# A change to a kernel

A Trainium2 kernel in raw Bass. Each change is traced through the code before it is run; then its result is given, and at the end why.

## The inputs

From the reference program:

~~~python
D_MODEL = 1024
BATCH = 1
SEQ = 256
DEPTH = 4
N_MIXERS = 3
SB_HEADS = 16
SB_HEAD_DIM = D_MODEL // SB_HEADS
SB_BLOCK = 128
SSD_EXPAND = 2
SSD_D_INNER = SSD_EXPAND * D_MODEL
SSD_HEAD_DIM = 64
SSD_HEADS = SSD_D_INNER // SSD_HEAD_DIM
SSD_GROUPS = 8
SSD_HPG = SSD_HEADS // SSD_GROUPS
SSD_STATE = 128
SSD_CONV = 4
SSD_CHUNK = 128
SSD_CONV_DIM = SSD_D_INNER + 2 * SSD_GROUPS * SSD_STATE
SSD_IN_DIM = SSD_D_INNER + SSD_CONV_DIM + SSD_HEADS
SSD_NORM_GROUP = SSD_D_INNER // SSD_GROUPS
SC_WIDTH = 3
D_FF = 2816
RMS_EPS = 1e-6
N_SB_LAYERS = (DEPTH + 2) // 3
N_SSD_LAYERS = (DEPTH + 1) // 3
N_SC_LAYERS = DEPTH // 3
kernel_name = "hybrid_sb_ssd_shortconv_macaron"
_drawn_inputs = setup_inputs
def setup_inputs(seed: int = 0) -> dict:
    key = jax.random.key(seed)
    ks = jax.random.split(key, 24)
    f32 = jnp.float32
    def wn(k, shape, fan_in):
        return jax.random.normal(k, shape, f32) * (fan_in ** -0.5)
    def gain(k, shape):
        return 1.0 + 0.01 * jax.random.normal(k, shape, f32)
    dt0 = jnp.exp(jax.random.uniform(ks[14], (N_SSD_LAYERS, SSD_HEADS), f32)
                  * (np.log(0.1) - np.log(0.001)) + np.log(0.001))
    dt_bias = dt0 + jnp.log(-jnp.expm1(-dt0))
    return {
        "x": jax.random.normal(ks[0], (BATCH, SEQ, D_MODEL), f32),
        "ffn1_norm": gain(ks[1], (DEPTH, D_MODEL)),
        "ffn1_w_gu": wn(ks[2], (DEPTH, D_MODEL, 2 * D_FF), D_MODEL),
        "ffn1_w_down": wn(ks[3], (DEPTH, D_FF, D_MODEL), D_FF),
        "mix_norm": gain(ks[4], (DEPTH, D_MODEL)),
        "ffn2_norm": gain(ks[5], (DEPTH, D_MODEL)),
        "ffn2_w_gu": wn(ks[6], (DEPTH, D_MODEL, 2 * D_FF), D_MODEL),
        "ffn2_w_down": wn(ks[7], (DEPTH, D_FF, D_MODEL), D_FF),
        "sb_w_qkv": wn(ks[8], (N_SB_LAYERS, D_MODEL, 3 * D_MODEL), D_MODEL),
        "sb_w_o": wn(ks[9], (N_SB_LAYERS, D_MODEL, D_MODEL), D_MODEL),
        "ssd_w_in": wn(ks[10], (N_SSD_LAYERS, D_MODEL, SSD_IN_DIM), D_MODEL),
        "ssd_conv_w": wn(ks[11], (N_SSD_LAYERS, SSD_CONV, SSD_CONV_DIM), SSD_CONV),
        "ssd_conv_b": 0.01 * jax.random.normal(ks[12], (N_SSD_LAYERS, SSD_CONV_DIM), f32),
        "ssd_dt_bias": dt_bias,
        "ssd_a_log": jnp.log(jax.random.uniform(ks[15], (N_SSD_LAYERS, SSD_HEADS), f32, 1.0, 16.0)),
        "ssd_d": gain(ks[16], (N_SSD_LAYERS, SSD_HEADS)),
        "ssd_norm": gain(ks[17], (N_SSD_LAYERS, SSD_D_INNER)),
        "ssd_w_out": wn(ks[18], (N_SSD_LAYERS, SSD_D_INNER, D_MODEL), SSD_D_INNER),
        "sc_w_in": wn(ks[19], (N_SC_LAYERS, D_MODEL, 3 * D_MODEL), D_MODEL),
        "sc_conv_w": wn(ks[20], (N_SC_LAYERS, SC_WIDTH, D_MODEL), SC_WIDTH),
        "sc_w_out": wn(ks[21], (N_SC_LAYERS, D_MODEL, D_MODEL), D_MODEL),
        "final_norm": gain(ks[22], (D_MODEL,)),
    }
def setup_inputs(seed=0):
    import zlib
    import numpy as np
    out = dict(_drawn_inputs(seed))
    spreads = {}
    factors = {'ffn1_norm': 5.483,
     'mix_norm': 2.973,
     'ffn2_norm': 7.427,
     'ssd_conv_b': 26.811,
     'ssd_d': 64.0,
     'ssd_norm': 56.256,
     'final_norm': 31.819}
    for name, (base, spread) in spreads.items():
        noise = np.random.default_rng([zlib.crc32(name.encode()), seed]).standard_normal(out[name].shape)
        drawn = base * np.exp(spread * noise) if base else spread * noise
        out[name] = __import__('jax').numpy.asarray(drawn.astype(out[name].dtype))
    for name, factor in factors.items():
        out[name] = (out[name] * factor).astype(out[name].dtype)
    return out
~~~

## The kernel

This version passes the check below. Parts that the changes do not touch are left out, as marked.

~~~python
from contextlib import ExitStack
import concourse.bass as bass
from concourse import mybir
F32 = mybir.dt.float32
F32R = mybir.dt.float32r
ACT = mybir.ActivationFunctionType
ALU = mybir.AluOpType
P = 128
SEQ, D, DFF = 256, 1024, 2816
HALVES = SEQ // P
KD = D // P
NB = D // 512
QUARTERS = NB * HALVES
EPS = 1e-6
HEADS, HEAD_DIM = 16, 64
HEADS_PER_J = 4
SSD_IN, SSD_INNER, SSD_G, SSD_HPG, SSD_P, SSD_N = 6176, 2048, 8, 4, 64, 128
SSD_HEADS = SSD_G * SSD_HPG
# ... lines 19 to 26 left out
UNITS = "PSHSPS"
DOWNS = (0, 2, 1, 2, 2, 1)
def unit_col(u):
    return sum(256 if kind == "H" else 512 for kind in UNITS[:u])
def down_parts(u):
    return 1 if UNITS[u] == "H" else 2
def ffn_order():
    order, turned, waiting = [], {}, []
    for u, kind in enumerate(UNITS):
# ... lines 36 to 38 left out
        lead, head = {"P": (1, 2), "H": (1, 2), "S": (2, 3)}[kind]
        if u:
            waiting += [(u - 1, f"D{j}") for j in range(down_parts(u - 1))]
        now, waiting = waiting[:DOWNS[u]], waiting[DOWNS[u]:]
# ... lines 43 to 48 stand in the diff
        else:
            order += now + own[head:]
    turned[u] = len(order) - 1
    return order + waiting + [(u, f"D{j}") for j in range(down_parts(u))], turned
FFN_ORDER, TURNED_AFTER = ffn_order()
N_UNITS, N_SUMS = len(UNITS), UNITS.count("S")
# ... lines 55 to 60 left out
PHASES = [("ffn", 0, 0), ("attention", 0, 0), ("ffn", 0, 1),
# ... lines 62 to 65 left out
def build_trunk(nc, x, ffn1_norm, ffn1_w_gu, ffn1_w_down, mix_norm, ffn2_norm, ffn2_w_gu,
# ... lines 67 to 69 left out
    base, total = [], 0
    for kind, _, _ in PHASES:
        base.append(total)
        total += BLOCKS[kind]
    base.append(total)
    n_phases = len(PHASES)
    def nth(kind, p):
        return sum(1 for k, _, _ in PHASES[:p] if k == kind)
# ... lines 78 to 84 stand in the diff
        return before(p, ssd=4 * SSD_G, conv=KD)
    def tap_base(p):
        return before(p, ssd=3 * 4 * SSD_G, conv=SC_W * KD)
# ... lines 88 to 90 left out
        return before(p, conv=KD)
    def mt_base(p):
        return before(p, attention=4, ssd=SSD_G, conv=KD)
    def mtp_base(p):
        return before(p, attention=4, ssd=SSD_G)
# ... lines 96 to 102 left out
    def rows(w, r0, nr, c0, nc_):
        return w[r0:r0 + nr * P, c0:c0 + nc_].rearrange("(k p) c -> p k c", p=P)
    def mixer_block(kind, index, i):
        if kind == "attention":
# ... lines 107 to 110 left out
            if i < 12:
                j, kh = divmod(i - 4, 2)
                return [(0, 256, 4, 512, rows(wqkv, 512 * kh, 4, 256 * j, 256)),
                        (256, 256, 4, 512, rows(wqkv, 512 * kh, 4, D + 256 * j, 256))]
            kh, n = divmod(i - 12, NB)
# ... lines 116 to 125 stand in the diff
                b0 = 2 * SSD_INNER
                return [(0, 256, 4, 512, rows(win, 512 * kh, 4, SSD_INNER + 256 * g, 256)),
                        (256, 128, 4, 512, rows(win, 512 * kh, 4, b0 + P * g, P)),
                        (384, 128, 4, 512, rows(win, 512 * kh, 4, b0 + SSD_G * SSD_N + P * g, P))]
            kq, n = divmod(i - 25, NB)
            return [(0, 512, 4, 512, rows(wout, 512 * kq, 4, 512 * n, 512))]
        win, wout = sc_w_in[index], sc_w_out[index]
        if i < 16:
            j, kh = divmod(i, 2)
            return [(P * s, P, 4, 3 * P, rows(win, 512 * kh, 4, D * c + P * j, P))
                    for s, c in enumerate((1, 2, 0))]
        kh, n = divmod(i - 16, NB)
        return [(0, 512, 4, 512, rows(wout, 512 * kh, 4, 512 * n, 512))]
# ... lines 139 to 145 stand in the diff
        kind, _, index = PHASES[p]
        if kind != "ffn":
            return len(mixer_block(kind, index, i))
# ... lines 149 to 163 left out
    for p, (kind, _, index) in enumerate(PHASES):
# ... lines 165 to 178 left out
    def sums_before(f, u):
        return N_SUMS * f + UNITS[:u].count("S")
# ... lines 181 to 183 left out
    with ctx:
        ctx.enter_context(nc.allow_non_contiguous_dma(reason="parameter rows"))
        def sb(name, shape, dt=F32):
            return ctx.enter_context(nc.sbuf_tensor(name, shape, dt))
        def sem(name):
            return ctx.enter_context(nc.semaphore(name))
# ... lines 190 to 193 left out
        xt_hi = sb("xt_hi", [P, KD, SEQ], F32R)
        xt_lo = sb("xt_lo", [P, KD, SEQ], F32R)
        mt_hi = sb("mt_hi", [P, 2 * KD, SEQ], F32R)
        mt_lo = sb("mt_lo", [P, 2 * KD, SEQ], F32R)
# ... lines 198 to 200 left out
        ident = sb("ident", [P, P])
# ... lines 202 to 209 left out
        rstd = sb("rstd", [P, 2])
        half_rstd = sb("half_rstd", [P, 2])
        rstd_diag = sb("rstd_diag", [P, HALVES, P])
        rstd_row = sb("rstd_row", [P, SEQ])
        neg_half = sb("neg_half", [P, 2])
        arena = sb("arena", [P, ARENA])
# ... lines 216 to 226 left out
        xg = area(QUARTERS * 512, True).rearrange("p (i c) -> p i c", i=QUARTERS)
        xn = area(HALVES * D).rearrange("p (h c) -> p h c", h=HALVES)
        squares = area(QUARTERS * 512).rearrange("p (i c) -> p i c", i=QUARTERS)
        sg, hid = squares[:, 0:2, :], squares[:, 2:4, :]
        p1 = area(512)
        p5 = area(512)
        p57 = area(512)
        p16 = area(512)
# ... lines 235 to 248 left out
        CH = 2 * SSD_HEADS
# ... lines 250 to 252 left out
        z_sb = area(HALVES * SSD_INNER).rearrange("p (h c) -> p h c", h=HALVES)
# ... lines 254 to 267 left out
        dt_bias_bc = sb("dt_bias_bc", [P, SSD_HEADS])
# ... lines 269 to 281 left out
        bank = [ctx.enter_context(nc.psum_tensor(f"bank{i}", [P, 512], F32)) for i in range(8)]
        up = bank[4:6]
        tb = bank[6:8]
# ... lines 285 to 289 left out
        block_used = sem("block_used")
# ... lines 291 to 300 left out
        acc_ready = sem("acc_ready")
        x_updated = sem("x_updated")
        sq_done = sem("sq_done")
# ... lines 304 to 310 stand in the diff
        xt_ps = sem("xt_ps")
        xg_done = sem("xg_done")
        xt_hi_done = sem("xt_hi_done")
        xt_lo_done = sem("xt_lo_done")
# ... lines 315 to 321 left out
        part_copied = sem("part_copied")
        part_summed = sem("part_summed")
# ... lines 324 to 343 left out
        dt_act, dt_dve = sem("dt_act"), sem("dt_dve")
# ... lines 345 to 347 left out
        zz_ps, zz_done = sem("zz_ps"), sem("zz_done")
# ... lines 349 to 360 left out
        def acc_wait(eng, p, i):
            kind = PHASES[p][0]
            if i == 3:
                eng.wait_ge(block_used, base[p + 1])
            elif kind == "ffn":
                eng.wait_ge(acc_ready, before(p, ffn=3, attention=2, ssd=2, conv=2) + i + 1)
            elif i == 1:
# ... lines 368 to 373 stand in the diff
            return first + KD * layer
        TAPS = N_NORM
        YNORM = N_NORM + N_TAP
# ... lines 377 to 379 left out
        def _(sp):
            def load_x(n):
                cols = slice(512 * n, 512 * (n + 1))
                sp.dma_start(x_res[:, :, cols], x[0].rearrange("(h p) c -> p h c", p=P)[:, :, cols]).then_inc(x_in[n], 16)
# ... lines 384 to 392 left out
            def load(m):
# ... lines 394 to 406 left out
                w_gu, w_down = ((ffn1_w_gu, ffn1_w_down), (ffn2_w_gu, ffn2_w_down))[index]
# ... lines 408 to 413 left out
                if name in ("H0", "H1"):
                    for half in range(2):
                        sp.dma_start(to[:, :, 256 * half:256 * (half + 1)],
                                     rows(w_gu[layer], 512 * int(name[1]), 4, DFF * half + unit_col(u), 256))\
# ... lines 418 to 424 stand in the diff
            load(0)
            load_x(1)
            load(1)
# ... lines 428 to 430 left out
            sp.dma_start(final_gain, final_norm.rearrange("(a d) -> a d", a=1).to_broadcast([P, D])).then_inc(gain_in, 16)
            for h in range(HALVES):
                for n in range(NB):
                    cols = slice(512 * n, 512 * (n + 1))
# ... lines 435 to 438 left out
        def _(pool):
            pool.memset(ident[:, :], 0.0).then_inc(const_zero, 1)
            pool.wait_ge(const_zero, 1)
            pool.affine_select(out=ident[:, :], in_=ident[:, :], compare_op=ALU.not_equal, fill=1.0,
                               base=0, pattern=[[-1, P]], channel_multiplier=1).then_inc(const_done, 1)
# ... lines 444 to 451 left out
            pool.affine_select(out=upper[:, :], in_=upper[:, :], compare_op=ALU.is_ge, fill=0.0,
                               base=0, pattern=[[1, P]], channel_multiplier=-1).then_inc(const_done, 1)
            pool.affine_select(out=neg_lower[:, :], in_=neg_lower[:, :], compare_op=ALU.is_ge, fill=0.0,
                               base=0, pattern=[[-1, P]], channel_multiplier=1).then_inc(const_done, 1)
            pool.affine_select(out=keep[:, :], in_=keep[:, :], compare_op=ALU.is_gt, fill=0.0,
                               base=0, pattern=[[1, P]], channel_multiplier=-1).then_inc(const_done, 1)
            pool.affine_select(out=bar[:, :], in_=bar[:, :], compare_op=ALU.is_gt, fill=-1e30,
                               base=0, pattern=[[1, P]], channel_multiplier=-1).then_inc(const_done, 1)
            pool.dma_start(dt_bias_bc[:, :], ssd_dt_bias.to_broadcast([P, SSD_HEADS])).then_inc(bc_in, 16)
            pool.dma_start(a_log_bc[:, :], ssd_a_log.to_broadcast([P, SSD_HEADS])).then_inc(bc_in, 16)
            pool.dma_start(d_bc[:, :], ssd_d.to_broadcast([P, SSD_HEADS])).then_inc(bc_in, 16)
            def root(mean, t, result, step_sem, first, done, scale):
                pool.tensor_scalar(t[:, 2:4], mean, scale, EPS, ALU.mult, ALU.add).then_inc(step_sem, 1)
                pool.wait_ge(step_sem, first)
                pool.tensor_tensor(result, t[:, 2:4], neg_half[:, :], ALU.pow).then_inc(done, 1)
            def phase_rstd(p):
                pool.wait_ge(sq_done, QUARTERS * (p + 1))
# ... lines 469 to 475 stand in the diff
                    pool.tensor_scalar(half_rstd[:, :], rstd[:, :], 0.5, None, ALU.mult).then_inc(half_done, 1)
                    return
                if rows_before(p) >= 1:
                    pool.wait_ge(row_ps, rows_before(p))
                for h in range(HALVES):
                    pool.tensor_scalar(rstd_diag[:, h, :], ident[:, :], rstd[:, h:h + 1], None,
                                       ALU.mult).then_inc(diag_done, 1)
            def weight_sums(p):
                _, layer, index = PHASES[p]
                w_gu = (ffn1_w_gu, ffn2_w_gu)[index][layer]
# ... lines 486 to 492 stand in the diff
                                   accum_op=ALU.add).then_inc(a3_in, 16)
                    pool.wait_ge(lo_done, base[p] + FFN_ORDER.index((u, "A1")) + 1)
                    pool.dma_start(stage[to][:, :].rearrange("p (k c) -> p k c", k=4), b22,
                                   accum_op=ALU.add).then_inc(a2_in, 16)
            for p in range(n_phases + 1):
                phase_rstd(p)
                if p < n_phases and PHASES[p][0] == "ffn":
                    weight_sums(p)
                if p < n_phases and PHASES[p][0] == "ssd":
# ... lines 502 to 507 stand in the diff
                    for q in range(4):
                        rows_ = seg_rows[16 * q:16 * (q + 1), :].rearrange("(a h) l -> a (h l)", a=1)
                        pool.dma_start(decay[:, q // 2, 4 * (q % 2):4 * (q % 2 + 1), :, :].rearrange("p g r l -> p (g r l)"),
                                       rows_.to_broadcast([P, 16 * P])).then_inc(seg_in[q], 16)
# ... lines 512 to 522 left out
        def _(act):
            def split(n):
                if n >= total:
                    return
                s, q, c = slot_of[n], n % SPLIT_SLOTS, block_columns(n)
                p = max(r for r in range(n_phases) if base[r] <= n)
                u, name = FFN_ORDER[n - base[p]] if PHASES[p][0] == "ffn" else (0, None)
                sums = sums_before(nth("ffn", p), u)
                if name in SUM_STEP:
                    act.wait_ge(w_summed, len(SUM_STEP) * sums + SUM_STEP[name])
                elif name == "A2":
                    act.wait_ge(a2_in, 16 * (sums + 1))
                elif name == "A3":
                    act.wait_ge(a3_in, 16 * (sums + 1))
                else:
                    act.wait_ge(stage_in[s], loaded[n])
                if n >= SPLIT_SLOTS:
                    act.wait_ge(block_used, n - SPLIT_SLOTS + 1)
                act.activation(w_hi[q][:, 0:c], stage[s][:, 0:c], ACT.Copy).then_inc(hi_done, 1)
            def entry(p):
                kind = PHASES[p][0] if p < n_phases else None
                def square(i):
# ... lines 545 to 547 left out
                    else:
                        act.wait_ge(x_updated, QUARTERS * (p - 1) + i + 1)
                    act.activation(squares[:, i, :], x_res[:, h, 512 * n:512 * (n + 1)], ACT.Square,
                                   accum_out=ss[:, i:i + 1]).then_inc(sq_done, 1)
# ... lines 552 to 570 stand in the diff
                    x_hi(1)
                    split(1)
                square(0)
# ... lines 574 to 581 left out
            def rstd_row_copy(p):
                act.wait_ge(row_ps, rows_before(p) + 1)
                act.activation(rstd_row[:, :], tb[1][:, 0:SEQ], ACT.Copy).then_inc(row_done, 1)
            def ffn(p):
                f, b0 = nth("ffn", p), base[p]
                def silu(u, i, cols, source):
                    if u == 0:
                        act.wait_ge(rstd_done, p + 1)
                    for h in range(HALVES):
                        if f + u >= 1:
                            act.wait_ge(gated, 2 * (N_UNITS * f + u))
                        act.wait_ge(block_used, b0 + i + 1)
# ... lines 594 to 600 stand in the diff
                    act.activation(to, from_[:, :], ACT.Copy).then_inc(part_copied, 1)
                def hidden_hi(u):
                    for b in range(down_parts(u)):
                        act.wait_ge(ht_ps, hidden_banks_before(f, u) + b + 1)
                        k = hidden_at(u) + 2 * b
                        act.activation(mt_hi[:, k:k + 2, :], tb[b][:, :].rearrange("p (j t) -> p j t", j=2),
                                       ACT.Copy).then_inc(ht_hi_done, 1)
# ... lines 608 to 612 left out
                def released(u, name, i):
# ... lines 614 to 619 left out
                    elif name == "A1":
                        part(p5, bank[5], i)
                    elif name == "A2":
                        part(p16, bank[4], i)
                    for v in range(N_UNITS):
# ... lines 625 to 636 stand in the diff
                        act.activation(par[:, N_NORM:], tb[0][:, 0:N_TAP + N_REST], ACT.Copy).then_inc(par_sb, 1)
                    if i >= 1:
                        released(*FFN_ORDER[i - 1], i - 1)
# ... lines 640 to 644 left out
            def attention(p):
# ... lines 646 to 674 left out
                for j in range(4):
                    split(b0 + 8 + 2 * j)
                    for m in range(HEADS_PER_J):
                        h = HEADS_PER_J * j + m
                        H = HEADS * a + h
# ... lines 680 to 695 left out
                o_hi(3)
                for i in (16, 17):
                    split(b0 + i)
# ... lines 699 to 704 stand in the diff
                def small_vectors():
                    act.wait_ge(cum2_ps, 1)
                    act.activation(acum_t[:, :], tb[0][0:CH, 0:P], ACT.Copy).then_inc(acum_t_done, 1)
                    act.activation(acum[:, :], tb[1][:, 0:CH], ACT.Copy).then_inc(dt_act, 1)
                    act.wait_ge(dt_act, 5)
                    act.activation(e_off[:, :], acum[:, SSD_HEADS:CH], ACT.Exp).then_inc(dt_act, 1)
                    act.wait_ge(dt_dve, 10)
                    act.activation(to_end[:, :], dts[:, 7, 0:SSD_HEADS], ACT.Exp).then_inc(dt_act, 1)
                act.wait_ge(dt_dve, 1)
                act.activation(dts[:, 1, :], dts[:, 0, :], ACT.Abs).then_inc(dt_act, 1)
                act.wait_ge(dt_act, 1)
                act.activation(dts[:, 2, :], dts[:, 1, :], ACT.Exp, scale=-1.0).then_inc(dt_act, 1)
                act.wait_ge(dt_act, 2)
# ... lines 718 to 731 stand in the diff
                    act.activation(d, d, ACT.Exp).then_inc(decay_done, 1)
                split(b0 + 4)
                z_copy(0)
# ... lines 735 to 771 left out
                def y_hi(g):
                    act.wait_ge(mt_ps, mtp_base(p) + g + 1)
                    for c in range(2):
                        k = YNORM + 2 * g + c
                        last = act.activation(mt_hi[:, 2 * g + c, :], up[0][:, c * SEQ:(c + 1) * SEQ], ACT.Copy,
                                              scale=par[:, k:k + 1])
# ... lines 778 to 836 left out
        def _(dve):
            def split(n):
                if n >= total:
                    return
                s, q, c = slot_of[n], n % SPLIT_SLOTS, block_columns(n)
                dve.wait_ge(hi_done, n + 1)
                dve.tensor_tensor(w_lo[q][:, 0:c], stage[s][:, 0:c], w_hi[q][:, 0:c].bitcast(F32),
                                  ALU.subtract).then_inc(lo_done, 1)
            def by_column(columns, rest):
                return columns.unsqueeze(2).to_broadcast([P, columns.shape[1], rest])
            def update(p, i):
# ... lines 848 to 853 left out
                dve.scalar_tensor_tensor(xq, acc(i)[:, :], half_rstd[:, h:h + 1] if kind == "ffn" else 1.0, xq,
                                         ALU.mult, ALU.add).then_inc(x_updated, 1)
            def entry(p):
                kind = PHASES[p][0] if p < n_phases else None
                def upd(i):
                    if p >= 1:
                        update(p - 1, i)
                def gain(i):
                    n = i // 2
                    dve.wait_ge(xt_ps, QUARTERS * p + i + 1)
                    dve.tensor_tensor(xg[:, i, :].rearrange("p (k t) -> p k t", k=4),
                                      tb[i % 2][:, :].rearrange("p (k t) -> p k t", k=4),
# ... lines 866 to 900 stand in the diff
                dve.wait_ge(rstd_done, p + 1)
                dve.wait_ge(gain_in, 16)
                for h in range(HALVES):
                    for n in range(NB):
                        cols = slice(512 * n, 512 * (n + 1))
                        dve.scalar_tensor_tensor(xn[:, h, cols], x_res[:, h, cols], rstd[:, h:h + 1],
                                                 final_gain[:, cols], ALU.mult, ALU.mult).then_inc(xn_done, 1)
            def ffn(p):
                f, b0 = nth("ffn", p), base[p]
                def hidden(u, i, cols, source):
                    for h in range(HALVES):
                        dve.wait_ge(silu_done, 2 * (N_UNITS * f + u) + h + 1)
                        dve.wait_ge(block_used, b0 + i + 1)
# ... lines 914 to 920 stand in the diff
                    dve.tensor_tensor(to, a, b, op).then_inc(part_summed, 1)
                def hidden_lo(u):
                    for b in range(down_parts(u)):
                        dve.wait_ge(ht_hi_done, hidden_banks_before(f, u) + b + 1)
                        k = hidden_at(u) + 2 * b
                        dve.tensor_tensor(mt_lo[:, k:k + 2, :], tb[b][:, :].rearrange("p (j t) -> p j t", j=2),
                                          mt_hi[:, k:k + 2, :].bitcast(F32), ALU.subtract).then_inc(ht_lo_done, 1)
# ... lines 928 to 953 left out
                def x_sums_lo():
                    for i in range(4):
                        dve.wait_ge(xs_hi_done, 4 * f + i + 1)
                        hi, lo = sum_pair(i)
                        dve.tensor_tensor(lo, x_sum[:, i, :].rearrange("p (k t) -> p k t", k=4), hi.bitcast(F32),
                                          ALU.subtract).then_inc(xs_lo_done, 1)
                def released(u, name, i):
                    if name == "U1":
                        hidden(u, i, 512, lambda h: bank[6 + h][:, :])
                    elif name == "H1":
                        hidden(u, i, 256, lambda h: bank[4 + h][:, 256:512])
                    elif name == "A3":
                        dve.wait_ge(block_used, b0 + i + 1)
# ... lines 967 to 979 stand in the diff
                        if TURNED_AFTER[v] == i:
                            hidden_lo(v)
                    if name == "A1" and not BY_DMA:
# ... lines 983 to 1000 left out
            def attention(p):
# ... lines 1002 to 1027 left out
                for j in range(4):
                    split(b0 + 8 + 2 * j)
                    for m in range(HEADS_PER_J):
                        h = HEADS_PER_J * j + m
                        H = HEADS * a + h
# ... lines 1033 to 1054 left out
                dve.wait_ge(semaphore, value)
            def ssd(p):
                b0 = base[p]
                split(b0 + 2)
# ... lines 1059 to 1067 stand in the diff
                chain(dt_dve, 4, dve.tensor_tensor(row(1), row(2), row(5), ALU.subtract))
                chain(dt_dve, 5, dve.reciprocal(row(2), row(4)))
                chain(dt_dve, 6, dve.tensor_tensor(row(5), row(1), row(2), ALU.mult))
                chain(dt_dve, 7, dve.scalar_tensor_tensor(row(4), row(0), 0.0, row(3), ALU.max, ALU.add))
                chain(dt_dve, 8, dve.tensor_tensor(row(6), row(4), row(5), ALU.add))
                dve.wait_ge(dt_act, 4)
                dve.scalar_tensor_tensor(pair(row(0)), pair(row(6)), -1.0, both(dts[:, 8, 0:SSD_HEADS]),
                                         ALU.mult, ALU.mult).then_inc(dt_dve, 1)
                chain(dta_split, 1, dve.tensor_scalar(upper_r[:, :], upper[:, :], 1.0, None, ALU.mult))
# ... lines 1077 to 1083 stand in the diff
                    for r in range(SSD_HPG):
                        col = SSD_HEADS * c + SSD_HPG * g + r
                        dve.tensor_scalar(decay[:, c, g, r, :], decay[:, c, g, r, :],
                                          acum[:, col:col + 1], 0.0, ALU.subtract, ALU.min).then_inc(seg_done, 1)
                split(b0 + 4)
                dve.wait_ge(dt_act, 5)
                dve.tensor_tensor(dts[:, 7, 0:SSD_HEADS], tb[1][:, CH:CH + SSD_HEADS],
                                  acum[:, 0:SSD_HEADS], ALU.subtract).then_inc(dt_dve, 1)
# ... lines 1092 to 1208 left out
        def _(pe):
            PASSES = ((0, 0), (0, 1), (1, 0))
            def parts_of(first):
                return (PASSES[:2], PASSES[2:]) if first else (PASSES,)
            def x_stationary(out_, x_, w, passes, start, stop):
                for a, b in passes:
                    mm = pe.matmul(out_, x_[a], w[b], start=start and (a, b) == (0, 0), stop=stop and (a, b) == (1, 0))
                return mm
# ... lines 1217 to 1221 left out
            def block_in(n):
                pe.wait_ge(lo_done, n + 1)
            def w_pair(n, c0, cols):
                q = n % SPLIT_SLOTS
                return w_hi[q][:, c0:c0 + cols], w_lo[q][:, c0:c0 + cols]
            def x_pair(k, t0=0, tokens=SEQ):
                return xt_hi[:, k, t0:t0 + tokens], xt_lo[:, k, t0:t0 + tokens]
            def transpose_entry(p, i):
# ... lines 1230 to 1232 left out
                if p == 0:
                    pe.wait_ge(x_in[n], 16)
                else:
# ... lines 1236 to 1260 stand in the diff
                if rows_before(p) == 0:
                    pe.wait_ge(const_done, 5)
                pe.wait_ge(diag_done, 2 * rows_before(p) + 2)
                pe.wait_ge(xg_done, QUARTERS * (p + 1))
                for h in range(HALVES):
                    mm = pe.matmul(tb[1][:, h * P:(h + 1) * P], ones[:, :], rstd_diag[:, h, :], start=True, stop=True)
                mm.then_inc(row_ps, 1)
            def ffn(p):
# ... lines 1269 to 1286 left out
                def first_block(n, kh):
                    for passes in parts_of(True):
                        for h in range(HALVES):
# ... lines 1290 to 1293 left out
                            for k in range(4):
                                mm = x_stationary(bank[4 + h][:, :], x_pair(4 * kh + k, h * P, P), w_pair(n, 512 * k, 512),
                                                  passes, start=kh == 0 and k == 0, stop=kh == 1 and k == 3)
# ... lines 1297 to 1317 left out
                def down(u, j, n):
                    first, last = u == 0 and j == 0, u == N_UNITS - 1 and j == down_parts(u) - 1
                    pe.wait_ge(ht_lo_done, hidden_banks_before(f, u) + j + 1)
                    for i in range(QUARTERS):
                        h, nb = i % 2, i // 2
# ... lines 1323 to 1413 left out
            def attention(p):
# ... lines 1415 to 1447 left out
                def scores(h):
                    j, m = divmod(h, HEADS_PER_J)
                    H = HEADS * a + h
# ... lines 1451 to 1521 left out
                fill(LAST_FILLERS[1])
                o_transpose(3)
                fill(LAST_FILLERS[2])
# ... lines 1525 to 1553 stand in the diff
                            pe.matmul(tb[1][:, 0:CH], upper_r[:, :], part[:, :],
                                      start=part is dta_hi, stop=part is dta_lo)
                        pe.matmul(tb[1][:, CH:CH + SSD_HEADS], ones[:, :], dts[:, 0, 0:SSD_HEADS],
                                  start=True, stop=True)
                        pe.matmul(tb[0][0:CH, 0:P], dts[:, 0, :], upper[:, :], start=True, stop=True).then_inc(cum2_ps, 1)
                def xbc_slice(g, s):
                    kh, c = divmod(s, 4)
# ... lines 1561 to 1566 stand in the diff
                               block_used if c == 3 else (raw_ps if kh == 1 else None))
                def x_to_tokens(g):
                    pe.wait_ge(chan_done, chan_base(p) + 4 * g + 2)
                    if g >= 1:
# ... lines 1571 to 1697 left out
~~~

## The check

Each version is built for the chip and then run in the instruction-level simulator with its race detector on. The run must end, and the outputs must be finite and agree with the reference within bounds. A version can fail by a data race, a semaphore race, a deadlock, NaN or inf, wrong values, a read of memory that it has not written, or a refusal by the build. The simulator fills memory that was never written with NaN and refuses most reads of bytes that still belong to an earlier tile.

## Change 1, to the kernel above

~~~diff
--- before.py
+++ after.py
@@ -43,6 +43,9 @@
         order += own[:lead]
         if u:
             turned[u - 1] = len(order) - 1
+        if kind == "S" and UNITS[u - 1] == "H":
+            order += now[:1]
+            now = now[1:]
         order += own[lead:head]
         if kind == "P":
             order += now[:1] + own[2:] + now[1:]
@@ -78,7 +81,7 @@
     def before(p, **per_phase):
         return sum(per_phase.get(k, 0) for k, _, _ in PHASES[:p])
     def rows_before(p):
-        return before(p, attention=1, conv=1)
+        return before(p, attention=1, ssd=1, conv=1)
     def raw_base(p):
         return before(p, ssd=3 * SSD_G, conv=2 * KD)
     def chan_base(p):
@@ -116,10 +119,10 @@
             return [(0, 512, 4, 512, rows(wo, 512 * kh, 4, 512 * n, 512))]
         if kind == "ssd":
             win, wout = ssd_w_in[index], ssd_w_out[index]
-            if i == 0:
+            if i == 1:
                 return [(0, SSD_HEADS, KD, SSD_HEADS, rows(win, 0, KD, SSD_IN - SSD_HEADS, SSD_HEADS))]
             if i < 9:
-                n, kh = divmod(i - 1, 2)
+                n, kh = divmod(max(i - 1, 0), 2)
                 return [(0, 512, 4, 512, rows(win, 512 * kh, 4, 512 * n, 512))]
             if i < 25:
                 g, kh = divmod(i - 9, 2)
@@ -139,7 +142,7 @@
     def block_columns(n):
         p = max(q for q in range(n_phases) if base[q] <= n)
         kind, i = PHASES[p][0], n - base[p]
-        if kind == "ssd" and i == 0:
+        if kind == "ssd" and i == 1:
             return KD * SSD_HEADS
         return 4 * 3 * P if kind == "conv" and i < 16 else BLOCK
     def dmas_of(p, i):
@@ -304,7 +307,9 @@
         rms_step = sem("rms_step")
         rstd_done = sem("rstd_done")
         diag_done = sem("diag_done")
-        ssd_diag = sem("ssd_diag")
+        xs_scaled = sem("xs_scaled")
+        xs2_hi_done = sem("xs2_hi_done")
+        xs2_lo_done = sem("xs2_lo_done")
         row_ps = sem("row_ps")
         row_done = sem("row_done")
         xn_done = sem("xn_done")
@@ -368,6 +373,17 @@
                 eng.wait_ge(block_used, base[p + 1] - 1)
             else:
                 eng.wait_ge(acc_ready, before(p, ffn=3, attention=2, ssd=2, conv=2) + i // 2 + 1)
+        def entry_pair(p, k):
+            if p < n_phases and PHASES[p][0] == "ssd":
+                return mt_hi[:, KD + k, :], mt_lo[:, KD + k, :]
+            return xt_hi[:, k, :], xt_lo[:, k, :]
+        def entry_quarter(p, i):
+            h, n = i % 2, i // 2
+            t = (slice(None), slice(4 * n, 4 * (n + 1)), slice(h * P, (h + 1) * P))
+            if PHASES[p][0] == "ssd":
+                t = (slice(None), slice(KD + 4 * n, KD + 4 * (n + 1)), slice(h * P, (h + 1) * P))
+                return mt_hi[t], mt_lo[t]
+            return xt_hi[t], xt_lo[t]
         def gains(p):
             kind, layer, which = PHASES[p]
             first = 4 * KD if kind != "ffn" else gain_of[("ffn", which)]
@@ -418,7 +434,7 @@
                           .then_inc(done, 16)
                     return
                 kh, half = {"G0": (0, 0), "G1": (1, 0), "U0": (0, 1), "U1": (1, 1),
-                            "B11": (0, 0), "B12": (0, 1), "B21": (1, 0), "B22": (1, 1)}[name]
+                            "B11": (0, 1), "B12": (0, 0), "B21": (1, 1), "B22": (1, 0)}[name]
                 sp.dma_start(to, rows(w_gu[layer], 512 * kh, 4, DFF * half + unit_col(u), 512)).then_inc(done, 16)
             load_x(0)
             load_norms()
@@ -469,7 +485,7 @@
                 pool.tensor_tensor(ms[:, 0:2], ss[:, 0:2], ss[:, 2:4], ALU.add).then_inc(rms_step, 1)
                 pool.wait_ge(rms_step, 2 * p + 1)
                 root(ms[:, 0:2], ms, rstd[:, :], rms_step, 2 * p + 2, rstd_done, 1.0 / D)
-                if p == n_phases or PHASES[p][0] == "ssd":
+                if p == n_phases:
                     return
                 pool.wait_ge(rstd_done, p + 1)
                 if PHASES[p][0] == "ffn":
@@ -486,7 +502,7 @@
                 for u in range(N_UNITS):
                     if UNITS[u] != "S":
                         continue
-                    b22 = rows(w_gu, 512, 4, DFF + unit_col(u), 512)
+                    b22 = rows(w_gu, 512, 4, unit_col(u), 512)
                     other, to = home[p, u, "B12"][0], home[p, u, "B11"][0]
                     pool.wait_ge(w_summed, 2 * sums_before(nth("ffn", p), u) + SUM_STEP["A1"])
                     pool.dma_start(stage[other][:, :].rearrange("p (k c) -> p k c", k=4), b22,
@@ -502,6 +518,7 @@
                     def y_root(g):
                         pool.wait_ge(y_act, 2 * (g + 1))
                         root(yss[:, :], yms, yrstd[:, :], y_pool, g + 1, y_rstd, 1.0 / (SSD_INNER // SSD_G))
+                    pool.wait_ge(xs2_lo_done, QUARTERS)
                     pool.wait_ge(acum_t_done, 1)
                     pool.dma_start(seg_rows, acum_t[:, :]).then_inc(seg_out, 16)
                     pool.wait_ge(seg_out, 16)
@@ -552,19 +569,12 @@
                 def x_hi(i):
                     h, n = i % 2, i // 2
                     act.wait_ge(xg_done, QUARTERS * p + i + 1)
-                    act.activation(xt_hi[:, 4 * n:4 * (n + 1), h * P:(h + 1) * P],
+                    act.activation(entry_quarter(p, i)[0],
                                    xg[:, i, :].rearrange("p (k t) -> p k t", k=4),
                                    ACT.Copy).then_inc(xt_hi_done, 1)
-                if kind is None or kind == "ssd":
+                if kind is None:
                     for i in range(QUARTERS):
                         square(i)
-                    if kind == "ssd":
-                        act.wait_ge(rstd_done, p + 1)
-                        for h in range(HALVES):
-                            act.activation(rstd_diag[:, h, :], ident[:, :], ACT.Copy,
-                                           scale=rstd[:, h:h + 1]).then_inc(ssd_diag, 1)
-                        for i in range(QUARTERS):
-                            x_hi(i)
                     return
                 if p == 0:
                     x_hi(0)
@@ -594,7 +604,7 @@
                         act.activation(sg[:, h, 0:cols], source(h), ACT.Silu,
                                        scale=rstd[:, h:h + 1]).then_inc(silu_done, 1)
                 def silu_summed(u, h):
-                    act.wait_ge(part_summed, 5 * sums_before(f, u) + (2, 5)[h])
+                    act.wait_ge(part_summed, 5 * sums_before(f, u) + 3 + h)
                     act.activation(sg[:, h, :], sg[:, h, :], ACT.Silu, scale=rstd[:, h:h + 1]).then_inc(silu_done, 1)
                 def part(to, from_, i):
                     act.wait_ge(block_used, b0 + i + 1)
@@ -625,12 +635,11 @@
                         if TURNED_AFTER[v] == i and (v, name) != (u, "A4"):
                             hidden_hi(v)
                 def released_by_sums(u, name):
-                    if name == "B21":
+                    if name == "A2":
                         silu_summed(u, 0)
-                    elif name == "A4":
                         silu_summed(u, 1)
-                        if u == N_UNITS - 1:
-                            hidden_hi(u)
+                    elif name == "A4" and u == N_UNITS - 1:
+                        hidden_hi(u)
                 for i in range(len(FFN_ORDER)):
                     if i == 2 and p == 0:
                         act.wait_ge(par_ps, 2)
@@ -699,6 +708,13 @@
             def ssd(p):
                 b0 = base[p]
                 split(b0 + 2)
+                rstd_row_copy(p)
+                for i in range(QUARTERS):
+                    h, n = i % 2, i // 2
+                    act.wait_ge(xs_scaled, i + 1)
+                    act.activation(xt_hi[:, 4 * n:4 * (n + 1), h * P:(h + 1) * P],
+                                   xg[:, i, :].rearrange("p (k t) -> p k t", k=4), ACT.Copy).then_inc(xs2_hi_done, 1)
+                split(b0 + 3)
                 act.add_instruction(mybir.InstLoadActFuncSet(
                     act_func_set_id=LOG_EXP_SET, name=nc.get_next_instruction_name(),
                     engine=mybir.EngineType.Activation))
@@ -718,14 +734,14 @@
                 act.activation(dts[:, 3, :], dts[:, 2, :], ACT.Ln, bias=1.0).then_inc(dt_act, 1)
                 act.wait_ge(bc_in, 48)
                 act.activation(dts[:, 8, 0:SSD_HEADS], a_log_bc[:, :], ACT.Exp).then_inc(dt_act, 1)
-                split(b0 + 3)
                 def z_copy(n):
                     for h in range(HALVES):
                         if h == 0:
                             act.wait_ge(zz_ps, n + 1)
                         else:
                             act.wait_ge(block_used, b0 + 2 * n + 3)
-                        act.activation(z_sb[:, h, 512 * n:512 * (n + 1)], up[h][:, :], ACT.Copy).then_inc(zz_done, 1)
+                        act.activation(z_sb[:, h, 512 * n:512 * (n + 1)], up[h][:, :], ACT.Copy,
+                                       scale=rstd[:, h:h + 1]).then_inc(zz_done, 1)
                 def decay_exp(s):
                     act.wait_ge(seg_done, SSD_HPG * (s + 1))
                     d = decay[:, s // SSD_G, s % SSD_G, :, :]
@@ -866,35 +882,26 @@
                                       by_column(par[:, gains(p) + 4 * n:gains(p) + 4 * (n + 1)], P),
                                       ALU.mult).then_inc(xg_done, 1)
                 def lo(i):
-                    h, n = i % 2, i // 2
                     dve.wait_ge(xt_hi_done, QUARTERS * p + i + 1)
-                    t = (slice(None), slice(4 * n, 4 * (n + 1)), slice(h * P, (h + 1) * P))
-                    dve.tensor_tensor(xt_lo[t], xg[:, i, :].rearrange("p (k t) -> p k t", k=4),
-                                      xt_hi[t].bitcast(F32), ALU.subtract).then_inc(xt_lo_done, 1)
+                    hi, lo_ = entry_quarter(p, i)
+                    dve.tensor_tensor(lo_, xg[:, i, :].rearrange("p (k t) -> p k t", k=4),
+                                      hi.bitcast(F32), ALU.subtract).then_inc(xt_lo_done, 1)
                 if kind is not None:
                     upd(0)
                     upd(1)
-                    if kind == "ssd":
-                        upd(2)
-                        upd(3)
                     gain(0)
-                    if kind != "ssd":
-                        upd(2)
+                    upd(2)
                     gain(1)
                     if p == 0:
                         split(0)
                     lo(0)
-                    if kind != "ssd":
-                        upd(3)
+                    upd(3)
                     gain(2)
                     lo(1)
-                    if kind != "ssd":
-                        split(base[p] + 1)
+                    split(base[p] + 1)
                     gain(3)
                     lo(2)
                     lo(3)
-                    if kind == "ssd":
-                        split(base[p] + 1)
                     return
                 for i in range(QUARTERS):
                     upd(i)
@@ -914,7 +921,7 @@
                         dve.tensor_tensor(hid[:, h, 0:cols], source(h), sg[:, h, 0:cols], ALU.mult).then_inc(gated, 1)
                 def hidden_summed(u, h):
                     dve.wait_ge(silu_done, 2 * (N_UNITS * f + u) + h + 1)
-                    dve.wait_ge(part_summed, 5 * sums_before(f, u) + 4)
+                    dve.wait_ge(part_summed, 5 * sums_before(f, u) + (2, 5)[h])
                     dve.tensor_tensor(hid[:, h, :], hid[:, h, :], sg[:, h, :], ALU.mult).then_inc(gated, 1)
                 def part_sum(u, to, a, b, copies, op):
                     dve.wait_ge(part_copied, 3 * sums_before(f, u) + copies)
@@ -967,13 +974,13 @@
                         part_sum(u, p57, p5, bank[6][:, :], 2, ALU.subtract)
                     elif name == "B21":
                         dve.wait_ge(block_used, b0 + i + 1)
-                        part_sum(u, sg[:, 0, :], bank[7][:, :], p1, 1, ALU.add)
+                        part_sum(u, hid[:, 0, :], bank[7][:, :], p1, 1, ALU.add)
                     elif name == "A2":
-                        part_sum(u, hid[:, 0, :], bank[5][:, :], p16, 3, ALU.subtract)
-                        part_sum(u, hid[:, 1, :], p57, p16, 3, ALU.subtract)
+                        part_sum(u, sg[:, 0, :], bank[5][:, :], p16, 3, ALU.subtract)
+                        part_sum(u, sg[:, 1, :], p57, p16, 3, ALU.subtract)
                     elif name == "A4":
                         dve.wait_ge(block_used, b0 + i + 1)
-                        part_sum(u, sg[:, 1, :], bank[6][:, :], p16, 3, ALU.add)
+                        part_sum(u, hid[:, 1, :], bank[6][:, :], p16, 3, ALU.add)
                         hidden_summed(u, 0)
                         hidden_summed(u, 1)
                     for v in range(N_UNITS):
@@ -1059,9 +1066,27 @@
                 row = lambda k: dts[:, k, :]
                 both = lambda v: v.unsqueeze(1).to_broadcast([P, 2, SSD_HEADS])
                 pair = lambda v: v.rearrange("p (c h) -> p c h", c=2)
-                dve.wait_ge(block_used, b0 + 1)
+                dve.wait_ge(row_done, rows_before(p) + 1)
+                for i in range(QUARTERS):
+                    h = i % 2
+                    x4 = xg[:, i, :].rearrange("p (k t) -> p k t", k=4)
+                    dve.tensor_tensor(x4, x4, rstd_row[:, h * P:(h + 1) * P].unsqueeze(1).to_broadcast([P, 4, P]),
+                                      ALU.mult).then_inc(xs_scaled, 1)
+                for i in range(QUARTERS):
+                    h, n = i % 2, i // 2
+                    t = (slice(None), slice(4 * n, 4 * (n + 1)), slice(h * P, (h + 1) * P))
+                    dve.wait_ge(xs2_hi_done, i + 1)
+                    dve.tensor_tensor(xt_lo[t], xg[:, i, :].rearrange("p (k t) -> p k t", k=4),
+                                      xt_hi[t].bitcast(F32), ALU.subtract).then_inc(xs2_lo_done, 1)
+                split(b0 + 3)
+                dve.wait_ge(block_used, b0 + 2)
+                dve.wait_ge(rstd_done, p + 1)
                 dve.wait_ge(bc_in, 48)
-                dve.tensor_tensor(pair(row(0)), pair(bank[0][:, 0:CH]), both(dt_bias_bc[:, :]), ALU.add).then_inc(dt_dve, 1)
+                for h in range(HALVES):
+                    cols = slice(SSD_HEADS * h, SSD_HEADS * (h + 1))
+                    mm = dve.scalar_tensor_tensor(row(0)[:, cols], bank[0][:, cols], rstd[:, h:h + 1], dt_bias_bc[:, :],
+                                                  ALU.mult, ALU.add)
+                mm.then_inc(dt_dve, 1)
                 dve.wait_ge(dt_act, 3)
                 chain(dt_dve, 2, dve.tensor_scalar(row(4), row(2), 1.0, None, ALU.add))
                 chain(dt_dve, 3, dve.tensor_scalar(row(5), row(4), 1.0, None, ALU.subtract))
@@ -1077,7 +1102,6 @@
                 dve.wait_ge(dt_dve, 9)
                 chain(dta_split, 2, dve.tensor_scalar(dta_hi[:, :], row(0), 1.0, None, ALU.mult))
                 dve.tensor_tensor(dta_lo[:, :], row(0), dta_hi[:, :].bitcast(F32), ALU.subtract).then_inc(dta_split, 1)
-                split(b0 + 3)
                 def segments(s):
                     c, g = divmod(s, SSD_G)
                     dve.wait_ge(seg_in[2 * c + g // 4], 16)
@@ -1236,25 +1260,17 @@
                     pe.wait_ge(x_updated, QUARTERS * (p - 1) + i + 1)
                 if i >= 2:
                     pe.wait_ge(xg_done, QUARTERS * p + i - 1)
-                if PHASES[p][0] == "ssd":
-                    pe.wait_ge(ssd_diag, 2 * nth("ssd", p) + h + 1)
                 for k in range(4):
                     xk = x_res[:, h, 512 * n + k * P:512 * n + (k + 1) * P]
-                    out_ = tb[i % 2][:, k * P:(k + 1) * P]
-                    if PHASES[p][0] == "ssd":
-                        mm = pe.matmul(out_, xk, rstd_diag[:, h, :], start=True, stop=True)
-                    else:
-                        mm = pe.transpose(out_, xk, ident[:, :])
+                    mm = pe.transpose(tb[i % 2][:, k * P:(k + 1) * P], xk, ident[:, :])
                 mm.then_inc(xt_ps, 1)
             def entry_early(p, i):
-                if p < n_phases and PHASES[p][0] != "ssd" and i >= 1:
+                if p < n_phases and i >= 1:
                     transpose_entry(p, i - 1)
             def entry_rest(p):
-                if p == 0 or PHASES[p][0] == "ssd":
+                if p == 0:
                     for i in range(QUARTERS - 1):
                         transpose_entry(p, i)
-                if PHASES[p][0] == "ssd":
-                    entry_last(p)
             def entry_last(p):
                 transpose_entry(p, QUARTERS - 1)
             def rstd_to_row(p):
@@ -1525,29 +1541,46 @@
                 out_projection(p, 1)
             def ssd(p):
                 b0 = base[p]
-                block_in(b0)
-                for h in range(HALVES):
-                    for k in range(KD):
-                        if h == 0 and k % 4 == 0:
-                            pe.wait_ge(xt_lo_done, QUARTERS * p + k // 2 + 2)
-                        mm = x_stationary(bank[0][:, SSD_HEADS * h:SSD_HEADS * (h + 1)], x_pair(k, h * P, P),
-                                          w_pair(b0, SSD_HEADS * k, SSD_HEADS), PASSES, start=k == 0, stop=k == KD - 1)
-                mm.then_inc(block_used, 1)
+                def z_pair(k, h):
+                    hi, lo = entry_pair(p, k)
+                    return hi[:, h * P:(h + 1) * P], lo[:, h * P:(h + 1) * P]
+                def dt_block():
+                    block_in(b0 + 1)
+                    for h in range(HALVES):
+                        for k in range(KD):
+                            if k % 4 == 0:
+                                pe.wait_ge(xt_lo_done, QUARTERS * p + 2 * (k // 4) + h + 1)
+                            mm = x_stationary(bank[0][:, SSD_HEADS * h:SSD_HEADS * (h + 1)], z_pair(k, h),
+                                              w_pair(b0 + 1, SSD_HEADS * k, SSD_HEADS), PASSES,
+                                              start=k == 0, stop=k == KD - 1)
+                    mm.then_inc(block_used, 1)
                 for nb in range(4):
                     for kh in range(2):
                         n = b0 + 1 + 2 * nb + kh
+                        if nb == kh == 0:
+                            n = b0
                         block_in(n)
-                        for h in range(HALVES):
-                            if kh == 0 and nb >= 1:
-                                pe.wait_ge(zz_done, 2 * (nb - 1) + h + 1)
-                            for k in range(4):
-                                mm = x_stationary(up[h][:, :], x_pair(4 * kh + k, h * P, P), w_pair(n, 512 * k, 512),
-                                                  PASSES, start=kh == 0 and k == 0, stop=kh == 1 and k == 3)
-                            if h == 1:
-                                mm.then_inc(block_used, 1)
-                            elif kh == 1:
-                                mm.then_inc(zz_ps, 1)
+                        for passes in parts_of(n == b0):
+                            for h in range(HALVES):
+                                if n == b0 and PASSES[0] in passes:
+                                    pe.wait_ge(xt_hi_done, QUARTERS * p + h + 1)
+                                elif n == b0:
+                                    pe.wait_ge(xt_lo_done, QUARTERS * p + h + 1)
+                                if kh == 0 and nb >= 1:
+                                    pe.wait_ge(zz_done, 2 * (nb - 1) + h + 1)
+                                for k in range(4):
+                                    mm = x_stationary(up[h][:, :], z_pair(4 * kh + k, h), w_pair(n, 512 * k, 512),
+                                                      passes, start=kh == 0 and k == 0, stop=kh == 1 and k == 3)
+                                if h == 0 and kh == 1:
+                                    mm.then_inc(zz_ps, 1)
+                                if n == b0 and h == 0 and PASSES[0] in passes:
+                                    entry_last(p)
+                        mm.then_inc(block_used, 1)
+                        if n == b0:
+                            rstd_to_row(p)
+                            dt_block()
                     if nb == 0:
+                        pe.wait_ge(row_done, rows_before(p) + 1)
                         pe.wait_ge(dt_dve, 9)
                         pe.wait_ge(dta_split, 3)
                         for part in (dta_hi, dta_lo):
@@ -1561,6 +1594,8 @@
                     n = b0 + 9 + 2 * g + kh
                     if c == 0:
                         block_in(n)
+                    if g == s == 0:
+                        pe.wait_ge(xs2_lo_done, QUARTERS)
                     if kh == 0 and g >= 1:
                         pe.wait_ge(tap_done, tap_count(p, g - 1, c, 3))
                     by_channel(n, kh, c, 512, bank[c][:, 0:SEQ],
~~~

### Trace

1. Hunks in order.
 - `ffn_order`: one D block moves ahead of `own[lead:head]` for an S unit after an H unit.
 - `rows_before`: ssd now counts 1, which touches `row_ps`, `row_done` and `diag_done`.
 - `mixer_block`, `block_columns`: the dt block goes from index 0 to 1, and z's first block from 1 to 0.
 - Semaphores: `ssd_diag` goes; `xs_scaled`, `xs2_hi_done` and `xs2_lo_done` come.
 - `entry_pair`, `entry_quarter`: ssd entry goes to `mt_hi/mt_lo[:, 8:16]`.
 - SP and Pool: the gate and up columns of the B blocks and of `b22` swap.
 - Pool: ssd now builds `rstd_diag`; there is a wait before the `decay` DMA.
 - ACT: ssd entry follows the common path; silu waits for `3 + h`, at A2; `rstd_row_copy`, second xt_hi copies and a scaled `z_copy` are added.
 - DVE: common entry; hid and sg swap; scaling of `xg`, second `xt_lo`, dt scaled by `rstd`; `split(b0 + 3)` moves.
 - PE: plain transposes, a split first z block, `entry_last`, `rstd_to_row`, `dt_block`, and new waits before tb[1] and before xBC.

2. Order. UNITS is P S H S P S and DOWNS is 0,2,1,2,2,1. At u=1 both D of unit 0 go out. At u=2 (1,D0) goes. At u=3 `now` = [(1,D1),(2,D0)], so (1,D1) moves up by one own block. Unit 1 was turned during unit 2, so `ht_lo_done` for it is already due. D order is unchanged, so first and last accumulation hold. At u=0 the test `UNITS[u-1]` is guarded by kind "S". The stage allocation that follows this order is left out.

3. Column swap. B11 becomes (kh 0, up), B12 (0, gate), B21 (1, up) and B22 (1, gate). Pool's `b22` is `unit_col(u)` at row 512, matching (1, 0). The first output column is now up and goes to `hid`: B21 gives half 0, A4 gives half 1. The second is gate and goes to `sg`, at A2. `part_summed` counts per unit are p57 → 1, B21 → 2, A2 → 3 and 4, A4 → 5. Silu waits 3 and 4; hidden waits 2 and 5. Both match.

4. Is `hid[:, 0]`, now written at B21, still being read by PE transposes of the previous unit? The turn comes after own[:2]. B21's sum is second, behind p57, which needs two copies, so B21 is a later block. DVE waits `block_used, b0 + i + 1` for it, and matmuls complete in program order, so the transposes have finished. `sg` at A2 was last read by DVE's own gating. Wait for copy 3 stands behind ACT's `block_used` wait at A2, which protects the bank read.

5. Could ACT's silu at A2 hang? It follows `part(p16, ...)` on ACT, and DVE's two sums need only copy 3. The sums at DVE's A2 do not need silu. The call position of `released_by_sums` is left out, but it previously blocked on DVE's B21 sum in the same manner. The last unit's `hidden_hi` stays at A4, where DVE gates before PE turns.

6. ssd weight blocks. i=0 gives divmod(0,2) = (0,0); i=1 is dt, 256 columns; i=2 gives (0,1); i=3 gives (1,0). PE uses n = b0, then b0+1 in `dt_block`, then b0+2, b0+3, the same mapping. `block_used` rises to b0+1 after z's first block, b0+2 after dt and b0+3 after z's second. DVE's dt wait is b0+2, and `z_copy(0)` half 1 waits b0+3. `zz_ps` still comes on kh=1, h=0. Inside the new loop `mm` is not overwritten by `entry_last`, whose own `mm` is local.

7. Entry into mt. Quarter 0 writes mt[8:12], tokens 0:128, once the first accumulator quarter is updated, while PE may still run the last down block of the preceding ffn. Does that block read 8..15? `hidden_at` is left out. Units start at 0,4,8,10,14,18 in 128-column steps; a ring of 16 or of 8 puts unit 5 at 2..5, and its D1 reads 4,5. Neither layout collides. If mt's upper half holds the x sums, their last reader is A2 of unit 5, an earlier PE block. This closes only by the likely layout.

8. Later writes to mt[8:16] in ssd are `y_hi(g)` and `y_lo(g)` for g ≥ 4. They follow PE work after all z blocks in program order, and DVE's `lo` reads ended in entry. Safe.

9. PE entry. Transposes 0, 1, 2 run in `entry_early` at accumulator steps 1, 2, 3. Transpose 2 needs `xg_done` 4p+1; DVE supplies it after upd(0), upd(1), gain(0). `entry_last` needs 4p+2 and x_updated of quarter 3, whose update waits for the finished previous phase. It sits after the high passes of h=0, which need only `xt_hi_done` 4p+1. In h=1 the wait is 4p+2, then the low pass needs `xt_lo_done` 4p+1 and 4p+2. No circle. `gain(3)` needs transpose 3, and `split(base[p]+1)` precedes it on DVE; the ACT half of that split was already outside the old ssd entry.

10. Banks. The last transposes leave tb[1] under `gain(3)`; `rstd_to_row` waits `xg_done` 4(p+1). ACT copies tb[1], and PE waits `row_done` before the cumulative products write tb[1]. tb[0] is freed by the same xg wait. `bank[0]` for dt: the `xt_lo_done` waits for h=0 follow upd(0), which read the accumulator. Counts for h: k//4=0 gives h+1, k//4=1 gives h+3, the right quarters.

11. `rstd_diag` reuse: Pool waits `row_ps` 1 for ssd, after attention; `diag_done` reaches 4, which PE waits as 2*1+2. conv becomes 2 and 6. `half_done` is untouched.

12. `xg` in place. DVE scales after `row_done`; its own `lo` waited every `xt_hi_done`, so ACT's reads of `xg` have ended and the DVE write has been observed, which matters since the Trainium skill's VectorE page says DRAIN does not protect a same-engine read. ACT copies on `xs_scaled`, DVE subtracts on `xs2_hi_done`. xt's old readers are earlier PE blocks behind `row_ps`. PE's first xBC slice waits `xs2_lo_done` 4. There is one ssd layer, so counts from zero are right.

13. Arena aliasing: who overwrites `xg` while it is read? `decay` is guarded by the new Pool wait. `z_sb` and the dts work on ACT come after `dt_dve` 1, which DVE raises after its last `xs2_lo_done` step. Ordered.

14. z scaled by `rstd[:, h]` on the token partition equals the normalised product. dt is bank0*rstd + bias for each 32-column half, with only one PSUM tensor input, legal on VectorE. xBC uses `xg` times the row of rstd by token. ACT's read of `rstd` is covered by `row_ps` through `diag_done`.

15. Splits. If there were two slots, ACT `split(b0+2)` needs block b0; `split(b0+3)` needs dt, which needs entry lo and the Pool diagonal, neither waiting on that split. DVE's `split(b0+3)` then precedes dt_dve. PE's wait for `dt_dve` 9 follows b0+2's block, which has its splits. No cycle.

16. The forecast is a pass. The riskiest new access is the entry write into mt[8:16] beside the last down block; `acc_ready` with the PE's in-order completion closes it for the layouts derived, though `hidden_at` is not printed. The residual risk is that layout and the stage allocation after the moved D block.

Verdict before the run: it passes the check (chance of passing: 82 in 100).

### Result

The version failed with a data race.

~~~text
RaceCondition: Single-core race (core 0)
READ(arena) without proper synchronization with prior op WRITE(arena) which is DVE instruction #35, but this READ is only synchronized with DVE instructions through #34.
Prior Instruction I-4108 : DVE TensorTensor wait:S[part_copied]>=2 out=[dt.float32@arena_set+7168:[[16000, 128], [1, 512]]] in=[dt.float32@arena_set+6656:[[16000, 128], [1, 512]], dt.float32@bank6_set:[[512, 128], [1, 512]]] op=AluOpType.subtract  update:S[part_summed]++1
Current Instruction I-4119 : DVE TensorTensor wait:S[part_copied]>=3 out=[dt.float32@arena_set+4608:[[16000, 128], [1, 512]]] in=[dt.float32@arena_set+7168:[[16000, 128], [1, 512]], dt.float32@arena_set+7680:[[16000, 128], [1, 512]]] op=AluOpType.subtract  update:S[part_summed]++1
~~~

## Trying a fix

The message names two DVE instructions: I-4108 writes `p57` at arena+7168 and is DVE instruction #35. I-4119, the second A2 sum, reads `p57` while synchronized only through #34. Its only wait is `part_copied` >= 3. Before the change, ACT ran `silu_summed(u, 0)` at B21 and waited there for `part_summed` + 2, so the third copy that ACT made afterwards carried DVE's first two sums back to DVE. The change moved that silu to A2, behind `part(p16, ...)`, and this path vanished. Queue order does not cover a same-engine read after a write. A repair must make DVE observe the `p57` sum before A2 reads it. Waiting for + 2 there restores the old knowledge without moving silu. At A4, `hidden_summed` already waits for its sums, and `gated` carries them to ACT.

~~~diff
--- before.py
+++ after.py
@@ -977,4 +977,5 @@
                         part_sum(u, hid[:, 0, :], bank[7][:, :], p1, 1, ALU.add)
                     elif name == "A2":
+                        dve.wait_ge(part_summed, 5 * sums_before(f, u) + 2)
                         part_sum(u, sg[:, 0, :], bank[5][:, :], p16, 3, ALU.subtract)
                         part_sum(u, sg[:, 1, :], p57, p16, 3, ALU.subtract)
~~~

The `p57` and B21 sums make counts 1 and 2 and stand before A2 in DVE's queue, so the wait is reachable and leaves out no increment already issued. It orders the write of `p57` before its reader in every S unit. The main remaining risk is a second fault that this one hid, since the run stopped in an ffn: the entry writes into `mt_hi[:, 8:16]`, whose ffn layout is not printed, or the arena reuse in ssd. A pass is more likely than not. Chance of passing: 77 in 100.

The patched version passed the check.

The run confirms that the message's race is gone and that no second one was hidden, the entry writes into `mt_hi[:, 8:16]` included; the patched version was not run on a chip. The patch cures the fault but orders more than needed: the first A2 sum now also waits, and for the B21 sum too. A wait for count 1 before the second A2 sum would do. That "B21" precedes "A2", and where ACT calls `released_by_sums`, rest on left-out lines. The column swap stays whole.

## Why change 1 failed

Deciding rule, from the message: program order on DVE does not order a read after a write; the reader needs a wait that covers the write, or an explicit drain between the two. Before the change a wait on ACT, ahead of copy 3, gave that cover. The Trainium skill's VectorE page also calls such a pair unsafe, but reports that one intervening DVE op removed the stale read; here the "B21" sum and the first "A2" sum stand between. Likely only the checker objects.

The trace in hindsight. Steps 3 to 5 handled the place and missed the pair. Step 3 matched the counts of `part_summed` against silu and `hidden_summed`, the two visible consumers. Step 4 asked about overwriting `hid` and `sg` and about the bank read behind copy 3, and step 5 only whether silu at "A2" could hang. Step 5's statement that DVE's two sums "need only copy 3" is false: the second also needs the `p57` sum. The move of `silu_summed(u, 0)` was judged by silu's own operands alone.

Listing the wait that moved with it, 5s + (2, 5)[0] = 5s + 2 with s for `sums_before(f, u)`, beside the `part_copied` increment that it used to precede would have shown what copy 3 stopped proving, since `part_sum` itself waits only on `part_copied`.

Step 12 invoked the rule that a same-engine read needs an observed write, for `xg`, yet the trace did not apply it to `p57`. The arithmetic of step 3 holds: sums 1, 2, 3 and 4, 5, silu waits 3 and 4, hidden waits 2 and 5. Step 16 named the entry write into `mt` as the riskiest access; the patched version passed with that write unchanged. Its forecast of a pass was wrong, and so was its list of the residual risk, which leaves out the read of `p57`.

To carry over. When a wait on one engine moves behind a semaphore increment, list every read or write on other engines that relied on that increment to carry the wait, including an engine's read of its own earlier result.
